# A change to a kernel

A Trainium2 kernel in Tile. Each change is traced through the code before it is run; then its result is given, and at the end why.

## The inputs

From the reference program:

~~~python
D_MODEL = 1024
BATCH = 1
SEQ = 512
DEPTH = 2
DEC_BATCH = 1
DEC_SEQ = 256
PAST_LEN = 128
HEAD_DIM = 64
N_ATT_HEADS = 8
D_ATT = N_ATT_HEADS * HEAD_DIM
D_CONV = D_MODEL - D_ATT
D_IN = 3 * D_ATT + 2 * D_CONV
CONV_KERNEL = 31
FFN_CONV_KERNEL = 3
D_FF = 2816
DILATED_PATTERNS = ((128, 1), (512, 4), (2048, 16))
N_BUCKETS = 32
REL_MAX_DIST = 1024
EPS = 1e-6
NEG = -1e30
ATT_SCALE = 1.0 / math.sqrt(HEAD_DIM)
kernel_name = "hybrid_dilated_conformer_encoder"
_drawn_inputs = setup_inputs
def setup_inputs(seed: int = 0) -> dict:
    key = jax.random.key(seed)
    ks = jax.random.split(key, 20)
    f32 = jnp.float32
    nrm = lambda k, shape, s: jax.random.normal(k, shape, f32) * s
    return {
        "x_prompt": nrm(ks[0], (BATCH, SEQ, D_MODEL), 1.0),
        "x_sample": nrm(ks[1], (DEC_BATCH, DEC_SEQ, D_MODEL), 1.0),
        "c_prompt": nrm(ks[2], (BATCH, D_MODEL), 1.0),
        "c_sample": nrm(ks[3], (DEC_BATCH, D_MODEL), 1.0),
        "rel_bias": nrm(ks[4], (N_BUCKETS, N_ATT_HEADS), 0.5),
        "norm1_g": 1.0 + nrm(ks[5], (DEPTH, D_MODEL), 0.05),
        "norm2_g": 1.0 + nrm(ks[6], (DEPTH, D_MODEL), 0.05),
        "w_ada": nrm(ks[7], (DEPTH, D_MODEL, 6 * D_MODEL), 0.5 * D_MODEL ** -0.5),
        "b_ada": nrm(ks[8], (DEPTH, 6 * D_MODEL), 0.02),
        "w_in": nrm(ks[9], (DEPTH, D_MODEL, D_IN), D_MODEL ** -0.5),
        "q_norm_g": 1.0 + nrm(ks[10], (DEPTH, HEAD_DIM), 0.05),
        "k_norm_g": 1.0 + nrm(ks[11], (DEPTH, HEAD_DIM), 0.05),
        "conv_dw_w": nrm(ks[12], (DEPTH, CONV_KERNEL, D_CONV), CONV_KERNEL ** -0.5),
        "conv_dw_b": nrm(ks[13], (DEPTH, D_CONV), 0.02),
        "conv_ln_g": 1.0 + nrm(ks[14], (DEPTH, D_CONV), 0.05),
        "conv_ln_b": nrm(ks[15], (DEPTH, D_CONV), 0.02),
        "w_out": nrm(ks[16], (DEPTH, D_MODEL, D_MODEL), D_MODEL ** -0.5),
        "w_up": nrm(ks[17], (DEPTH, D_MODEL, 2 * D_FF), D_MODEL ** -0.5),
        "ffn_dw_w": nrm(ks[18], (DEPTH, FFN_CONV_KERNEL, D_FF), FFN_CONV_KERNEL ** -0.5),
        "w_down": nrm(ks[19], (DEPTH, D_FF, D_MODEL), D_FF ** -0.5),
    }
def setup_inputs(seed=0):
    import zlib
    import numpy as np
    out = dict(_drawn_inputs(seed))
    spreads = {}
    factors = {'rel_bias': 3.025,
     'norm1_g': 4.844,
     'q_norm_g': 8.0,
     'k_norm_g': 8.0,
     'conv_dw_b': 8.0,
     'conv_ln_g': 4.951,
     'conv_ln_b': 8.0}
    for name, (base, spread) in spreads.items():
        noise = np.random.default_rng([zlib.crc32(name.encode()), seed]).standard_normal(out[name].shape)
        drawn = base * np.exp(spread * noise) if base else spread * noise
        out[name] = __import__('jax').numpy.asarray(drawn.astype(out[name].dtype))
    for name, factor in factors.items():
        out[name] = (out[name] * factor).astype(out[name].dtype)
    return out
~~~

## The kernel

This version passes the check below. Parts that the changes do not touch are left out, as marked.

~~~python
import heapq
import math
from contextlib import ExitStack
import numpy as np
import concourse.bass as bass
import concourse.tile as tile
from concourse import mybir
from concourse._compat import with_exitstack
from concourse.masks import make_identity
F32 = mybir.dt.float32
F32R = mybir.dt.float32r
AF = mybir.ActivationFunctionType
ALU = mybir.AluOpType
PSUM = bass.MemoryType.PSUM
P = 128
D = 1024
NT = 768
S0, S1 = 512, 256
GROUPS = ((0, S0), (S0, S1))
L = 2
KD = D // P
HD = 64
NH = 8
DFF = 2816
NF = DFF // P
TAPS = 31
PAD = TAPS // 2
OFF1 = S0 + PAD
UPW = NT + 3 * PAD
ACW = NT + PAD
EPS = 1e-6
BIG = 1e30
CHUNKS = (4, 4, 4, 4, 2, 4)
RAW = 5
ACT = 28
HALF = NT // 2
SEVEN = (6, 1)
SUMS_FROM = (NF, 1)
SUMS_RATE = (0.0, 1.1)
AR = 2
PAIRS = 4
ADA_MIX = (2, 20)
ADA_FFN = (2, 56)
RATES = (0.7, 0.7, 0.5, 0.8)
GAPS = (0.9, 0.9, 0.6)
AT_DELAY = (0.5, 2.5, 2.2, 2.0)
LN_DELAY = (1.6, 2.0, 1.6, 1.0)
QK_DELAY = (3.0, 2.5)
TILE_GAP = (0.8, 0.5)
SUM_DELAY = (1.0, 8.0)
SQ_DELAY = (0.0, 1.0)
LIVE = 5
NORM_ACT = True
class Times:
    def __init__(self):
        self.free = {}
        self.ready = {}
    def of(self, *aps):
        return max([self.ready.get(a.tensor.name, 0.0) for a in aps] or [0.0])
def _width(a):
    return math.prod(list(a.shape)[1:])
class Engine:
    def __init__(self, times, engine, name):
        self.t, self.e, self.name = times, engine, name
        times.free[name] = 0.0
    def cost(self, op, out, ins, kw):
        n = max(_width(out), max([_width(a) for a in ins] or [0]) if op == "tensor_reduce" else 0)
        space = any(a.space == PSUM for a in ins)
        if self.name == "DVE":
            pointer = sum(_width(a) == 1 for a in ins) > 0 and op in ("scalar_tensor_tensor",)
            rate = 0.55 if op in ("tensor_scalar", "tensor_copy", "tensor_scalar_mul") and not space and n >= 64 else 1.042
            return (n * rate + 150 + 65 * pointer + 85 * ("accum_out" in kw)) / 1e3
        if self.name == "ACT":
            fixed = 160 if space else 200
            return (n * 0.833 + fixed + 80 * (not isinstance(kw.get("scale", 1.0), float)) + 190 * ("accum_out" in kw)) / 1e3
        if self.name == "POOL":
            return 2.4 if kw.get("op") == ALU.pow else (n * 2.15 + 200) / 1e3
        return 0.0
    def __getattr__(self, op):
        f = getattr(self.e, op)
        def call(*args, par=1, **kw):
            named = [kw[k] for k in ("out", "accum_out") if isinstance(kw.get(k), bass.AP)]
            ins = [a for k, a in kw.items() if isinstance(a, bass.AP) and k not in ("out", "accum_out")]
            plain = [a for a in args if isinstance(a, bass.AP)]
            outs = named if "out" in kw else plain[:1] + named
            ins += plain if "out" in kw else plain[1:]
            r = f(*args, **kw)
            t = self.t
            start = max(t.free[self.name], t.free["PE"] if self.name != "PE" else 0.0, t.of(*ins))
            if self.name == "PE":
                if op == "transpose":
                    d, late = 0.109, 0.2
                else:
                    m = args[2] if len(args) > 2 else kw["rhs"]
                    n = _width(m)
                    d = (n * 0.4336 + 7 if m.dtype == F32R else max(n * 1.7, 200)) / 1e3 / par
                    late = 0.2
                t.free["PE"] = start + d
                end = start + d + late
            else:
                end = t.free[self.name] = start + self.cost(op, outs[0], ins, kw)
                end += 0.06
            for o in outs:
# ... lines 104 to 107 left out
def encoder(ctx: ExitStack, tc: tile.TileContext, xT, cT, rel_bias, onehot, nlog, wada, wadaT, wada_g2, bada,
# ... lines 109 to 112 left out
    V, S, G = (Engine(times, e, n) for e, n in ((nc.vector, "DVE"), (nc.scalar, "ACT"), (nc.gpsimd, "POOL")))
    pool = lambda name, bufs, **k: ctx.enter_context(tc.tile_pool(name=name, bufs=bufs, **k))
# ... lines 115 to 118 left out
    att = pool("att", 4)
# ... lines 120 to 122 left out
    def at(name):
        return act.tile([P, NT], F32R, tag="act", name=name)
    def af(name):
        return act.tile([P, NT], F32, tag="act", name=name)
    def wide(name, w, kind=F32):
        return act.tile([P, w], kind, tag="wide", name=name, bufs=5)
    def bank(name):
        return psum.tile([P, 512], F32, tag="ps", name=name)
    busy = [0]
    def tmp(name, held=True):
        busy[0] += held
        return att.tile([P, 512], F32, tag="sp", name=name, bufs=6)
    def st(name, n):
        return small.tile([P, n], F32, tag=f"s{n}", name=name)
    clock = [0.0]
    times.free["PE"] = 0.0
    seq = [0]
    due = []
    done = set()
    demand = {}
    side = {"gen": None, "gap": 1.0, "acc": 0.0}
    conv_bg = {"gen": None, "rate": 0.0, "acc": 0.0}
    def after(dt, fn):
        seq[0] += 1
        heapq.heappush(due, (clock[0] + dt, seq[0], fn))
    def task(fn, *aps):
        state = []
        def run():
            if not state:
                state.append(1)
                fn()
        after(max(times.of(*aps) - clock[0], 0.0), run)
        return run
    def run_due():
        while due and due[0][0] <= clock[0]:
            heapq.heappop(due)[2]()
    def conv_step(force=False):
        if conv_bg["gen"] is not None and (force or conv_bg["acc"] >= 0.86):
            conv_bg["acc"] -= 0.86
            if next(conv_bg["gen"], 0) == 0:
                conv_bg["gen"] = None
    def side_step():
        if side["gen"] is not None and next(side["gen"], 0) == 0:
            side["gen"] = None
    def tick(dt, main=True):
        clock[0] += dt
        times.free["PE"] = clock[0]
        run_due()
        if main:
            feed()
        if conv_bg["gen"] is not None:
            conv_bg["acc"] = min(conv_bg["acc"] + dt * conv_bg["rate"], 2.0)
            conv_step()
        if main and side["gen"] is not None:
            side["acc"] = min(side["acc"] + dt, 1.5 * side["gap"])
            if side["acc"] >= side["gap"]:
                side["acc"] -= side["gap"]
                side_step()
    def wait(*keys):
        for key in keys:
            while key not in done:
                if key in demand:
                    demand.pop(key)()
                elif due:
                    t, _, fn = heapq.heappop(due)
                    clock[0] = max(clock[0], t)
                    fn()
                elif side["gen"] is not None:
                    side_step()
                elif conv_bg["gen"] is not None:
                    conv_step(True)
                else:
                    raise RuntimeError(f"nothing left to emit for {key}")
    ident = const.tile([P, P], F32, name="ident")
    make_identity(nc, ident)
    ones = const.tile([P, 1], F32, name="ones")
    V.memset(ones, 1.0)
    mhalf = const.tile([P, 16], F32, name="mhalf")
    V.memset(mhalf, -0.5)
    sel = const.tile([P, 2], F32, name="sel")
# ... lines 203 to 206 left out
    def load_const(name, src):
        t = const.tile(list(src.shape), F32, name=name)
        nc.sync.dma_start(t, src)
        return t
    c_sb = load_const("c_sb", cT)
    sc = const.tile([P, KD, 32], F32, name="sc")
# ... lines 213 to 217 left out
    x = [const.tile([P, NT], F32, name=f"x{j}") for j in range(KD)]
    for j in range(KD):
        nc.sync.dma_start(x[j], xT[:, j, :])
    stream = []
    def ada_items(l, kind, js):
        return [("a", l, kind, j, q) for j in js for q in range(2)]
    def layer_items(l):
        mix = [w_in[l, u] for u in range(20)]
        mix += [w_out[l, u] for u in range(8)]
        ff, u0, f = [], 0, 0
        pend, later = 0, []
        for n, nk in enumerate(CHUNKS):
            hold = nk if n == len(CHUNKS) - 1 else 1
            for i in range(nk):
                ups = [w_up[l, 2 * f], w_up[l, 2 * f + 1]]
                if n < SEVEN[l]:
                    ff += [("w", a) for a in ups]
                else:
                    ff += [("A", ups[0]), ("G", ups[1]), ("S", None)] + later + [("B", None), ("R", None)]
                    later = []
                f += 1
                if i == hold - 1:
                    later = [("w", w_down[l, u0 + q]) for q in range(pend)]
                    u0 += pend
                if n < SEVEN[l] or n == len(CHUNKS) - 1 and i == nk - 1:
                    ff += later
                    later = []
            pend = nk
        ff += [("w", w_down[l, u0 + q]) for q in range(pend)]
        return [("w", a) for a in mix], ff
    def spread(items, extra, first, last):
        out, n = [], 0
        for i, it in enumerate(items):
            out.append(it)
            while n < len(extra) and i >= first + n * (last - first) / len(extra):
                out.append(extra[n])
                n += 1
        return out
# ... lines 256 to 265 left out
    def source(it):
        if it[0] == "a":
            return wada[it[3] + KD * (it[2] == 2), it[4]]
        if it[0] == "d":
            return wada_g2[it[2] - 40] if it[1] == 0 else wadaT[it[1] - 1, it[2]]
        return it[1]
    loaded = []
    state = {"item": 0, "live": 0, "n": 0, "fed": 0.0, "hold": True, "raws": 0}
    ready = []
    held = {}
    def load_ahead(most=RAW):
        while len(loaded) < len(stream):
            it = stream[len(loaded)]
            sums = any(a[0] in "AGSBR" for a in stream[state["item"]:len(loaded) + 1])
            if it[0] in "SBR":
                loaded.append(None)
                continue
            if state["raws"] >= min(most, RAW - sums):
                return
            r = wraw.tile([P, 8 * P], F32, tag="raw", name=f"raw{len(loaded)}")
            nc.sync.dma_start(r, source(it))
            loaded.append(r)
            state["raws"] += 1
    mod = [const.tile([P, 48, 2], F32, name=f"mod{l}") for l in range(L)]
    A = [const.tile([P, 2, KD, 2], F32, name=f"A{l}") for l in range(L)]
    opened = {}
    def ada_rows(ps, w, k0):
        for k in range(w.shape[1]):
            c = 32 * ((k0 + k) % 4)
            nc.tensor.matmul(ps[c:c + 32, :256], sc[:, k0 + k, :], w[:, k, :],
                             start=(k0 + k < 4), stop=(k0 + k >= 4), tile_position=(0, c))
        clock[0] += 0.13 * w.shape[1]
    def ada_columns(l, kind, j, ps):
        r = small.tile([P, 256], F32, tag="ar", name=f"ar{l}{kind}{j}", bufs=AR)
        S.activation(r, ps[:, :256], AF.Copy)
        def second():
            p2 = bank(f"adb{l}{kind}{j}")
            cols = (8 + j, j) if kind == 0 else (32 + j, 24 + j) if kind == 1 else (16 + 2 * j, 17 + 2 * j)
            for i, c in enumerate(cols):
                nc.tensor.matmul(p2[:, 2 * i:2 * i + 2], r[:, i * P:(i + 1) * P], sel, start=True, stop=True)
            for i, c in enumerate(cols):
                V.tensor_scalar_add(mod[l][:, c, :], p2[:, 2 * i:2 * i + 2], bada_sb[:, l, c:c + 1])
            if kind < 2:
                V.tensor_scalar(A[l][:, kind, j, :], mod[l][:, cols[0], :], 1.0, ng_sb[:, l, kind, j:j + 1],
                                        op0=ALU.add, op1=ALU.mult)
            clock[0] += 0.4
            done.add(("mod", l, kind, j))
        after(0.8, second)
    def ada(l, kind, j, q, r):
        if q == 0:
            opened[l, kind, j] = bank(f"ada{l}{kind}{j}")
        ps = opened[l, kind, j]
        ada_rows(ps, r.rearrange("p (k n) -> p k n", k=4), 4 * q)
        if q == 1:
            ada_columns(l, kind, j, ps)
    rows = {}
    def condition_rows():
        for g in range(2):
            t = rows[g] = att.tile([P, 1024], F32, tag="PT", name=f"cr{g}", bufs=3)
            for b in range(2):
                p = bank(f"cr{g}{b}")
                for k in range(4):
                    nc.tensor.transpose(p[:, k * P:(k + 1) * P], sc[:, 4 * b + k, g:g + 1].to_broadcast([P, P]), ident)
                S.activation(t[:, 512 * b:512 * b + 512], p, AF.Copy)
        rows["out"] = att.tile([P, 1024], F32, tag="PT", name="cro", bufs=3)
    def ada_dots(l, t, r):
        if not rows:
            condition_rows()
        for g in range(2):
# ... lines 335 to 347 left out
    def consume():
# ... lines 349 to 362 left out
        else:
# ... lines 364 to 366 left out
            if it[0] == "B":
                state["live"] -= 1
                held["b"] = True
                hi, lo = (whl.tile([P, 4 * P], F32R, tag=f"{c}b", name=f"w{c}{n}", bufs=1) for c in "hl")
            else:
                hi = whl.tile([P, 8 * P], F32R, tag="hi", name=f"wh{n}")
                lo = whl.tile([P, 8 * P], F32R, tag="lo", name=f"wl{n}")
# ... lines 374 to 381 left out
    def whole(n, r, hi, lo, freed=1):
# ... lines 383 to 385 left out
        else:
            def low():
                if n in open_low:
                    open_low.remove(n)
                    S.activation(lo, r, AF.Copy, scale=-1.0)
                    nc.gpsimd.dma_start(out=lo, in_=r, accum_op=ALU.add)
                    state["raws"] -= freed
                    load_ahead()
# ... lines 394 to 396 left out
    def in_turn(n, steps):
        left = list(steps)
        def go():
            if left:
                left.pop(0)[0]()
                if left:
                    after(max(times.of(*left[0][1]) - clock[0], 0.0), go)
        def force():
            while left:
                left.pop(0)[0]()
        low_of[n] = force
        go()
    def split(hi, lo, r):
        return [(lambda: S.activation(hi, r, AF.Copy), (r,)), (lambda: V.tensor_tensor(lo, r, hi.bitcast(F32), op=ALU.subtract), (hi,))]
    def first_block(n, r, hi, lo):
        held["a"] = r
        in_turn(n, split(hi, lo, r))
    def sums(n, r, hi, lo):
        a, g = held["a"], held["g"]
        s = held["s"] = wraw.tile([P, 8 * P], F32, tag="raw", name=f"sum{n}")
        state["raws"] += 1
        def add():
            V.tensor_tensor(s[:, :512], g[:, :512], g[:, 512:], op=ALU.add)
            V.tensor_tensor(s[:, 512:], s[:, :512], a[:, :512], op=ALU.subtract)
        held["sums"] = n
        in_turn(n, [(add, ())] + split(hi, lo, s))
    def last_block(n, r, hi, lo):
        held["last"] = n
        in_turn(n, split(hi[:, :512], lo[:, :512], held["g"][:, 512:]))
# ... lines 426 to 430 left out
        def add():
            V.tensor_tensor(g[:, :512], a[:, :512], g[:, :512], op=ALU.subtract)
            V.tensor_tensor(g[:, 512:], a[:, 512:], s[:, 512:], op=ALU.subtract)
        def freed():
            V.tensor_tensor(lo, g, hi.bitcast(F32), op=ALU.subtract)
            state["raws"] -= 3
            load_ahead()
        in_turn(n, [(add, ())] + split(hi, lo, g)[:1] + [(freed, (hi,))])
    def feed():
        if not state["hold"] and state["item"] < len(stream) and clock[0] - state["fed"] >= (1.3 if stream[state["item"]][0] in "wad" else 0.6):
            kind = stream[state["item"]][0]
            if kind in "adG" or kind == "B" and not held.get("b") or kind != "B" and state["live"] < PAIRS and len(ready) < (2 if kind == "w" and stream[state["item"] - 1][0] in "wad" else 4):
                consume()
    def unit():
        while not ready:
            consume()
        u = ready.pop(0)
        if u[2] in low_of:
            low_of.pop(u[2])()
        return u[:2]
    def release(n=1):
        state["live"] -= n
    def kslices(u):
        return [(u[0][:, k * P:(k + 1) * P], u[1][:, k * P:(k + 1) * P]) for k in range(8)]
    def three(ps, wh, wl, xh, xl, first, last):
        nc.tensor.matmul(ps, wl, xh, start=first, stop=False)
        nc.tensor.matmul(ps, wh, xl, start=False, stop=False)
        nc.tensor.matmul(ps, wh, xh, start=False, stop=last)
    def span(g):
        o, w = GROUPS[g]
        return slice(o, o + w)
# ... lines 462 to 474 left out
    def rowcast(r, n, name):
        p = bank(name)
        for i in range(n):
            nc.tensor.transpose(p[:, i * P:(i + 1) * P], r[:, i:i + 1].to_broadcast([P, P]), ident)
        return p
    def rstd(p, n, scale, name):
        v = st(name + "v", 16)
        V.tensor_scalar(v[:, :n], p, scale, EPS, op0=ALU.mult, op1=ALU.add)
        r = st(name + "r", 16)
        G.tensor_tensor(r[:, :n], v[:, :n], mhalf[:, :n], op=ALU.pow)
        return r
# ... lines 486 to 489 left out
        held = {}
        def add(j):
            sq = tmp(f"sq{tag}{j}", False)
            S.activation(sq[:, :w], x[j][:, span(g)], AF.Square)
            after(SQ_DELAY[1], lambda: gather(j, sq))
        def gather(j, sq):
            if j > 0:
                V.tensor_tensor(sq[:, :w], held["sq"][:, :w], sq[:, :w], op=ALU.add)
            held["sq"] = sq
            if j == KD - 1:
                after(SUM_DELAY[g], sums)
        def sums():
            p = bank(f"ns{tag}")
            for i in range(n):
                nc.tensor.matmul(p[:, i:i + 1], held["sq"][:, i * P:(i + 1) * P], ones, start=True, stop=True)
            clock[0] += 0.2 * n
            r = rstd(p[:, :n], n, 1.0 / D, f"n{tag}")
            after(0.9, lambda: cast(r))
        def cast(r):
            rb = rowcast(r, n, f"nb{tag}")
            clock[0] += 0.11 * n
            for j in range(KD):
                after(0.3 + TILE_GAP[g] * j, lambda j=j: tile_of(j, rb))
        def tile_of(j, rb):
            if hs[j] is None:
                hs[j] = (at(f"h{l}{h}_{j}h"), at(f"h{l}{h}_{j}l"))
            wait(("mod", l, h, j))
            modulate(l, h, j, (g,), hs[j], (rb[:, :w],), G)
# ... lines 518 to 532 left out
    def accumulate(l, gate, ot, g, ps):
        V.scalar_tensor_tensor(x[ot][:, span(g)], ps, mod[l][:, gate + ot, g:g + 1], x[ot][:, span(g)],
                                       op0=ALU.mult, op1=ALU.add)
    def part(l, gate, xs, name):
        nk = len(xs)
        for q in range(nk):
            u = kslices(unit())
            for i in range(8 // nk):
                ot = q * (8 // nk) + i
                (ps,) = product([u[i * nk:(i + 1) * nk]], xs, f"{name}_{ot}")
                for g in range(2):
                    accumulate(l, gate, ot, g, ps[g])
            release()
    def last_part(l, gate, xs, name, nxt, need=None):
        us = []
        for g, (o, w) in enumerate(GROUPS):
            if need:
                wait((need, g))
            add = nxt and square_sums(*nxt[:2], g, nxt[2])
            for ot in range(KD):
                if g == 0 and ot % 2 == 0:
                    us.append(kslices(unit()))
                ps = bank(f"{name}_{ot}{g}")[:, :w]
                for k in range(4):
                    three(ps, *us[ot // 2][4 * (ot % 2) + k], xs[k - 4][0][:, span(g)], xs[k - 4][1][:, span(g)], k == 0, k == 3)
                    tick(3 * (w / 2400 + 0.003))
                accumulate(l, gate, ot, g, ps)
                if nxt:
                    after(SQ_DELAY[0], lambda add=add, ot=ot: add(ot))
                else:
                    nc.sync.dma_start(yT[:, ot, span(g)], x[ot][:, span(g)])
                if g == 1 and ot % 2:
                    release()
    def setup():
        c = {}
        c["qkg"] = qkg_sb
        c["cw"] = load_const("cw_sb", conv_w)
        c["cv"] = load_const("cv_sb", conv_v)
        c["fw"] = load_const("fw_sb", ffn_w)
        qs = const.tile([P, L], F32, name="qs_sb")
        V.tensor_scalar_mul(qs, c["qkg"][:, :, 0], -1.0 / math.sqrt(HD))
        c["qs"] = qs
        return c
    bt = dram.tile([NH, 1024], F32, name="bt")
    def bias_by_distance():
        rb_sb = const.tile([32, NH], F32, name="rb_sb")
# ... lines 579 to 584 left out
            def half(b=b, oh=oh, nl=nl):
                p = bank(f"bt{b}")
                nc.tensor.matmul(p[:NH, :], rb_sb, oh[:32, :512], start=True, stop=True)
                V.scalar_tensor_tensor(nl[:NH, :512], p[:NH, :], -1.0, nl[:NH, :512], op0=ALU.mult, op1=ALU.add)
                nc.sync.dma_start(bt[:, b * 512:(b + 1) * 512], nl[:NH, :512])
            after(12.0 + b, half)
    tables = []
    def bias_table(l, h):
        t = att.tile([P, 896], F32, tag="G", name=f"G{l}_{h}", bufs=3)
        a = bt[h:h + 1, :]
        nc.sync.dma_start(t, bass.AP(tensor=a.tensor, offset=a.offset, ap=[[1, P], [1, 896]]))
        tables.append(t)
    def backward(a):
        (ps, pn), (fs, fn) = a.ap
        return bass.AP(tensor=a.tensor, offset=a.offset + fs * (fn - 1), ap=[[ps, pn], [-fs, fn]])
    def mixer(l, K, hs, nxt):
# ... lines 601 to 607 left out
        def gate_tile(i, pv, pg):
            up[i] = wide(f"up{l}_{i}", UPW)
            nc.gpsimd.memset(up[i][:, 0:PAD], 0.0)
            nc.gpsimd.memset(up[i][:, PAD + S0:OFF1 + PAD], 0.0)
            nc.gpsimd.memset(up[i][:, UPW - PAD:UPW], 0.0)
            for g, (o, w) in enumerate(GROUPS):
                sg = tmp(f"sg{l}{i}{g}", False)
                S.activation(sg[:, :w], pg[g], AF.Sigmoid)
                o2 = PAD + (OFF1 if g else 0)
                V.tensor_tensor(up[i][:, o2:o2 + w], pv[g], sg[:, :w], op=ALU.mult)
            done.add(("up", i))
# ... lines 619 to 632 left out
        def mean(i):
            p = bank(f"lm{l}{i}")
            for c in range(6):
                o = c * P if c < 4 else OFF1 + (c - 4) * P
                nc.tensor.matmul(p[:, c:c + 1], acc[i][:, o:o + P], ones, start=True, stop=True)
            clock[0] += 1.1
            if i == 0:
                V.tensor_scalar_mul(mu[:, :6], p[:, :6], 1.0 / 512)
            else:
                V.scalar_tensor_tensor(mu[:, :6], p[:, :6], 1.0 / 512, mu[:, :6], op0=ALU.mult, op1=ALU.add)
            if i == 3:
                after(0.4, lambda: centre(0))
# ... lines 645 to 651 left out
            def one(i):
                if i < 4:
                    z = acc[i][:, o2:o2 + w]
                    V.tensor_tensor(z, z, mb[:, :w], op=ALU.subtract)
                    sq.append(tmp(f"ls{l}{g}{i}", False))
                    S.activation(sq[i][:, :w], z, AF.Square)
                if i > 1:
                    V.tensor_tensor(sq[i - 1][:, :w], sq[i - 2][:, :w], sq[i - 1][:, :w], op=ALU.add)
                if i < 4:
                    after(LN_DELAY[0] * n / 4, lambda: one(i + 1))
                else:
                    after(LN_DELAY[1], lambda: variance(g, sq[3]))
            one(0)
        def variance(g, sq):
            o, w = GROUPS[g]
            n = w // P
            p2 = bank(f"lv{l}{g}")
            for a in range(n):
                nc.tensor.matmul(p2[:, a:a + 1], sq[:, a * P:(a + 1) * P], ones, start=True, stop=True)
            r = rstd(p2[:, :n], n, 1.0 / 512, f"lr{l}{g}")
            clock[0] += 0.2 * n
            if g == 0:
                after(0.5, lambda: centre(1))
            after(LN_DELAY[2], lambda: scale_shift(g, r))
# ... lines 676 to 713 left out
        def values(hh):
            for hp in (2 * hh, 2 * hh + 1):
                vt[hp] = af(f"v{l}_{hp}")
            def evacuate(pr, ps):
                for i in range(2):
                    S.activation(vt[2 * hh + i][:, pr * 256:(pr + 1) * 256].rearrange("p (a n) -> p a n", a=2),
                                         ps.rearrange("p (a n) -> p a n", a=2)[:, :, i * P:(i + 1) * P], AF.Copy)
            tokens(hh, "v", evacuate)
            done.add(("v", hh))
# ... lines 723 to 732 left out
                def moments():
                    ss = st(f"hs{tag}", 16)
                    V.tensor_reduce(out=ss[:, :8], in_=heads(sq), op=ALU.add, axis=mybir.AxisListType.X)
                    busy[0] -= 1
                    r = rstd(ss[:, :8], 8, 1.0 / HD, f"hr{tag}")
                    after(QK_DELAY[0], lambda: scale(r))
                def scale(r):
                    qn = tmp(f"hn{tag}")
                    V.tensor_tensor(heads(qn), heads(ps), r[:, :8].unsqueeze(2).to_broadcast([P, 8, HD]), op=ALU.mult)
                    after(QK_DELAY[1], lambda: turn(qn))
# ... lines 743 to 757 left out
        def attention():
# ... lines 759 to 768 left out
            def start(n):
# ... lines 770 to 779 left out
                den = small.tile([P, 1], F32, tag="den", name=f"den{tag}")
                def soft():
                    sp = hold["sp"] = tmp(f"sp{tag}")
                    B = tables[base + 2 * hp + s]
                    c0 = 384 - P * i
                    V.tensor_tensor_reduce(out=sp[:, :w], in0=ps[:, :w], in1=backward(B[:, 896 - c0 - w:896 - c0]),
                                                   op0=ALU.add, op1=ALU.min, scale=1.0, scalar=3e38, accum_out=nm)
                    S.activation(sp[:, :w], sp[:, :w], AF.Exp, scale=-1.0, bias=nm, accum_out=den)
                    if last[2 * hp + s] == n and 2 * hp + s + 3 < NH:
                        bias_table(l, 2 * hp + s + 3)
                    after(AT_DELAY[1], normal)
                def normal():
                    sp = hold["sp"]
                    V.reciprocal(den, den)
                    if NORM_ACT:
                        S.activation(sp[:, :w], sp[:, :w], AF.Copy, scale=den)
                    else:
                        V.tensor_scalar_mul(sp[:, :w], sp[:, :w], den)
                    after(AT_DELAY[2], turn)
                def turn():
                    sp = hold["sp"]
                    busy[0] -= 1
                    if qi == 0:
                        pts[hp, g, qh, s] = att.tile([P, 4, 256], F32, tag="PT", name=f"PT{tag}", bufs=3)
                    PT = pts[hp, g, qh, s]
# ... lines 805 to 839 left out
        conv_bg["gen"] = conv_taps()
# ... lines 841 to 869 left out
        for i in range(2 - l, 4):
# ... lines 871 to 874 left out
            gate_tile(i, pv, pg)
        conv_bg["rate"] = RATES[1]
        values(0)
        qk(0, 0)
        qk(0, 1)
        side["gen"] = attention()
        conv_bg["rate"] = RATES[2]
        side["gap"] = GAPS[0]
        qk(1, 0)
# ... lines 884 to 889 left out
        wait(("att", 2), ("att", 3))
        conv_bg["rate"] = RATES[3]
        part(l, 16, cat[2:4], f"pb{l}")
        wait(("conv", 0))
        last_part(l, 16, cat, f"pc{l}", nxt, "conv")
    def ffn(l, K, hs, nxt):
        key = ("h", l, 1)
        def hidden(f, ua, ug):
            gc = af(f"gc{l}_{f}")
            hi, lo = at(f"hh{l}_{f}"), at(f"hl{l}_{f}")
            for g, (o, w) in enumerate(GROUPS):
                z = gc[:, o:o + w]
                w0, w1, w2 = (K["fw"][:, l, f, t:t + 1] for t in range(3))
                S.activation(z, ug[g], AF.Copy, scale=w1)
                V.scalar_tensor_tensor(z[:, 1:], ug[g][:, :w - 1], w0, z[:, 1:], op0=ALU.mult, op1=ALU.add)
                V.scalar_tensor_tensor(z[:, :w - 1], ug[g][:, 1:], w2, z[:, :w - 1], op0=ALU.mult, op1=ALU.add)
                S.activation(z, z, AF.Gelu_apprx_tanh)
                V.tensor_tensor(z, ua[g], z, op=ALU.mult)
            S.activation(hi, gc, AF.Copy)
            G.tensor_tensor(lo, gc, hi.bitcast(F32), op=ALU.subtract)
            return hi, lo
        blocks = {}
        def column(k, c):
            sl = slice(c * HALF, (c + 1) * HALF)
            return hs[k][0][:, sl], hs[k][1][:, sl]
        def token_sums():
            def home(i):
                if i < 5:
                    return wide(f"ts{l}_{i}", NT, F32R)
                if i < 8:
                    return att.tile([P, NT], F32R, tag="G", name=f"ts{l}_{i}", bufs=3)
                if i < 11:
                    return att.tile([P, NT], F32R, tag="PT", name=f"ts{l}_{i}", bufs=3)
                return None
            def keep(i, k, t):
                b = home(4 * i + k)
                if b is None:
                    hi, lo = (att.tile([P, 512], F32R, tag="sp", name=f"ts{l}_{c}", bufs=6)[:, :HALF] for c in "hl")
                else:
                    hi, lo = b[:, :HALF], b[:, HALF:]
                blocks[i, k] = (hi, lo)
                S.activation(hi, t, AF.Copy)
                V.tensor_tensor(lo, t, hi.bitcast(F32), op=ALU.subtract)
            def minus(p, q, name):
                t, u = (tmp(f"{c}{name}", False)[:, :HALF] for c in "tu")
                V.tensor_tensor(t, p[0].bitcast(F32), q[0].bitcast(F32), op=ALU.subtract)
                yield 1
                V.tensor_tensor(u, p[1].bitcast(F32), q[1].bitcast(F32), op=ALU.subtract)
                yield 1
                V.tensor_tensor(t, t, u, op=ALU.add)
                yield 1
                return t
            for k in range(4):
                t = yield from minus(column(k, 1), column(k, 0), f"s1{l}{k}")
                keep(0, k, t)
                yield 1
                p = column(k + 4, 1)
                u = tmp(f"s2{l}{k}", False)[:, :HALF]
                V.tensor_tensor(u, p[0].bitcast(F32), t, op=ALU.subtract)
                yield 1
                V.tensor_tensor(u, u, p[1].bitcast(F32), op=ALU.add)
                yield 1
                keep(1, k, u)
                yield 1
            while any(it[0] == "d" for it in stream[state["item"]:]):
                yield 1
            for k in range(4):
                t = yield from minus(column(k + 4, 1), column(k, 1), f"s3{l}{k}")
                keep(2, k, t)
                yield 1
        def last_sums():
            for k in range(4):
                t, u = (tmp(f"{c}4{l}{k}", False)[:, :HALF] for c in "tu")
                p, q, to = column(k + 4, 0), blocks[1, k], column(k, 1)
                V.tensor_tensor(t, p[0].bitcast(F32), q[0].bitcast(F32), op=ALU.subtract)
                V.tensor_tensor(u, p[1].bitcast(F32), q[1].bitcast(F32), op=ALU.subtract)
                V.tensor_tensor(t, t, u, op=ALU.add)
                S.activation(to[0], t, AF.Copy)
                V.tensor_tensor(to[1], t, to[0].bitcast(F32), op=ALU.subtract)
        def seven(f):
            tag = f"{l}_{f}"
            def add(ps, u, half, xs, first):
                for k in range(4):
                    b = slice((4 * half + k) * P, (4 * half + k + 1) * P)
                    for m, (p, q) in enumerate(((1, 0), (0, 1), (0, 0))):
                        nc.tensor.matmul(ps, u[p][:, b], xs[k][q], start=first and k == 0 and m == 0, stop=k == 3 and m == 2,
                                         skip_group_check=True)
                    tick(3 * (HALF / 2400 + 0.003))
            b11, b21, b22 = ([column(k + 4 * i, c) for k in range(4)] for i, c in ((0, 0), (1, 0), (1, 1)))
            t1, t2, t3 = ([blocks[i, k] for k in range(4)] for i in range(3))
            t4 = [column(k, 1) for k in range(4)]
            left, right = slice(0, HALF), slice(HALF, NT)
            w0, w1, w2 = (K["fw"][:, l, f, t:t + 1] for t in range(3))
            zs = []
            o = {}
            def into(to, bank_, plus):
                if plus is None:
                    S.activation(to, bank_, AF.Copy)
                else:
                    V.tensor_tensor(to, bank_, plus, op=ALU.add)
            def scaled(g):
                c, w = GROUPS[g]
                z = tmp(f"gz{tag}{g}", False)[:, :w]
                o["gz", g] = z
                S.activation(z, o["gv"][:, c:c + w], AF.Copy, scale=w1)
                chain(f"t{g}", lambda: taps(g), z)
            def taps(g):
                c, w = GROUPS[g]
                z, gv = o["gz", g], o["gv"]
                V.scalar_tensor_tensor(z[:, 1:], gv[:, c:c + w - 1], w0, z[:, 1:], op0=ALU.mult, op1=ALU.add)
                V.scalar_tensor_tensor(z[:, :w - 1], gv[:, c + 1:c + w], w2, z[:, :w - 1], op0=ALU.mult, op1=ALU.add)
                chain(f"e{g}", lambda: gelu(g), z)
            def gelu(g):
                S.activation(o["gz", g], o["gz", g], AF.Gelu_apprx_tanh)
            tail = []
            def chain(name, fn, *aps):
                tail.append(task(fn, *aps))
            def settle():
                while tail:
                    tail.pop(0)()
            def times_gelu():
                settle()
                for g, (c, w) in enumerate(GROUPS):
                    V.tensor_tensor(o["av"][:, c:c + w], o["av"][:, c:c + w], o["gz", g], op=ALU.mult)
            def ends():
                hi, lo = at(f"hh{tag}"), at(f"hl{tag}")
                S.activation(hi, o["av"], AF.Copy)
                G.tensor_tensor(lo, o["av"], hi.bitcast(F32), op=ALU.subtract)
                o["out"] = (hi, lo)
            def written(*names):
                for n in names:
                    times.ready[o[n].tensor.name] = clock[0] + 0.25
            def first():
                o["x"], o["y"], o["z"] = (bank(f"{c}{tag}")[:, :HALF] for c in "xyz")
                o["a"] = unit()
                add(o["x"], o["a"], 0, b11, True)
                written("x")
                o["av"] = af(f"av{tag}")
                o["s1"] = task(lambda: into(o["av"][:, left], o["x"], None), o["x"])
            def second():
                add(o["y"], o["a"], 1, b21, True)
                release()
                written("y")
                o["s1"]()
                o["c11"] = task(lambda: into(o["av"][:, left], o["y"], o["av"][:, left]), o["y"])
            def third():
                o["s"] = unit()
                o["s1"]()
                add(o["x"], o["s"], 1, t2, False)
                written("x")
                o["s2"] = task(lambda: into(o["av"][:, right], o["x"], None), o["x"])
            def fourth():
                add(o["z"], o["s"], 0, t1, True)
                release()
                written("z")
                o["s2"]()
                o["b"], o["r"] = unit(), unit()
                add(o["x"], o["r"], 0, t3, False)
                written("x")
                o["gv"] = af(f"gv{tag}")
                def both():
                    into(o["gv"][:, left], o["x"], None)
                    o["c22"] = task(lambda: into(o["gv"][:, right], o["z"], o["gv"][:, left]), o["gv"])
                o["s3"] = task(both, o["x"])
            def fifth():
                o["c11"]()
                add(o["y"], o["b"], 0, t4, True)
                held["b"] = False
                written("y")
                o["s3"]()
                o["c22"]()
                o["c21"] = task(lambda: into(o["gv"][:, left], o["y"], o["gv"][:, left]), o["y"])
            def sixth():
                o["c22"]()
                add(o["z"], o["r"], 1, b22, False)
                release()
                written("z")
                o["c21"]()
                for g in range(2):
                    scaled(g)
                o["c12"] = task(lambda: into(o["av"][:, right], o["z"], o["av"][:, right]), o["z"])
            def last():
                o["c12"]()
                def one():
                    times_gelu()
                    o["e2"] = task(ends, o["av"])
                o["e1"] = task(one, *[o["gz", g] for g in range(2)], o["av"])
            def out():
                o["e1"]()
                o["e2"]()
                return o["out"]
# ... lines 1081 to 1083 left out
        hid = []
        waiting = []
        def finish(n, i, last):
            nonlocal pend, hid
            nk = CHUNKS[n]
            if i == (nk if n == len(CHUNKS) - 1 else 1) - 1 and pend:
                part(l, 40, [h() for h in pend], f"pd{l}_{n}")
            hid.append(last)
            if i == nk - 1:
                pend, hid = hid, []
        before = None
        for n, nk in enumerate(CHUNKS):
            if n == SEVEN[l]:
                while conv_bg["gen"] is not None:
                    conv_step(True)
                last_sums()
            for i in range(nk):
                if f == SUMS_FROM[l]:
                    conv_bg.update(gen=token_sums(), rate=SUMS_RATE[l], acc=0.0)
                if n >= SEVEN[l]:
                    step = seven(f)
                    step[0]()
                    if before:
                        before[2][4]()
                    step[1]()
                    if before:
                        before[2][5]()
                    step[2]()
                    if before:
                        before[2][6]()
                        finish(*before[:2], before[2][7])
                    step[3]()
                    if before:
                        before[2][7]()
                    before = (n, i, step)
                else:
                    if f == 0:
                        us = [kslices(unit()) for _ in range(2)]
# ... lines 1122 to 1124 left out
                        (a,) = product([kslices(unit())], hs, f"a{l}_{f}")
                        release()
                        (g,) = product([kslices(unit())], hs, f"g{l}_{f}")
                        release()
                    pair = hidden(f, a, g)
                    finish(n, i, lambda pair=pair: pair)
                f += 1
        if before:
            before[2][4]()
            before[2][5]()
            before[2][6]()
            finish(*before[:2], before[2][7])
        last_part(l, 40, [h() for h in pend], f"pe{l}", nxt)
    first = []
    def load_first(n):
        while len(first) < min(KD, n):
            j = len(first)
            parts = []
            for q, (k0, k1) in enumerate(((0, 3), (3, 6), (6, 8))):
                t = af(f"ad0{j}{q}").rearrange("p (k n) -> p k n", k=3)
                nc.sync.dma_start(t[:, :k1 - k0, :], wada0[j, k0:k1].rearrange("k p n -> p k n"))
                parts.append((t[:, :k1 - k0, :], k0))
            first.append(parts)
    def ada_first(j):
        load_first(j + 5)
        ps = bank(f"ada00{j}")
        for t, k0 in first[j]:
            ada_rows(ps, t, k0)
        ada_columns(0, 0, j, ps)
# ... lines 1154 to 1158 left out
    def first_norm():
        sq = None
        for j in range(KD):
            t = af(f"sq{j}")
            S.activation(t, x[j], AF.Square)
            if sq is not None:
                V.tensor_tensor(t, sq, t, op=ALU.add)
            sq = t
        p = bank("ns00")
        for i in range(6):
            nc.tensor.matmul(p[:, i:i + 1], sq[:, i * P:(i + 1) * P], ones, start=True, stop=True)
        r = rstd(p[:, :6], 6, 1.0 / D, "n00")
        ada_first(0)
# ... lines 1172 to 1176 left out
    def first_tile(j, rb):
        wait(("mod", 0, 0, j))
        hs[j] = (at(f"h00_{j}h"), at(f"h00_{j}l"))
        modulate(0, 0, j, range(2), hs[j], [rb[:, span(g)] for g in range(2)], V)
# ... lines 1181 to 1185 left out
    K = setup()
# ... lines 1187 to 1192 left out
def _bucket(rel):
    n = -rel
    half = 16
    ret = (n < 0).astype(np.int32) * half
    n = np.abs(n)
    max_exact = half // 2
    large = max_exact + (np.log(np.maximum(n, 1) / max_exact) / np.log(1024 / max_exact)
                         * (half - max_exact)).astype(np.int32)
    large = np.minimum(large, half - 1)
    return (ret + np.where(n < max_exact, n, large)).astype(np.int32)
def _distance_constants():
    d = 511 - np.arange(1024)
    onehot = np.zeros((32, 1024), np.float32)
    onehot[_bucket(d), np.arange(1024)] = 1.0
    count = np.zeros(1024, np.int64)
    for window, dil in ((128, 1), (512, 4), (2048, 16)):
        count += (d % dil == 0) & (np.abs(d) <= (window // (2 * dil)) * dil)
    nlog = np.where(count > 0, -np.log(np.maximum(count, 1)), BIG).astype(np.float32)
    return onehot, np.ascontiguousarray(np.broadcast_to(nlog, (NH, 1024)))
def _tiles(w, nk, nn):
    l, k, n = w.shape
    w = w.reshape(l, k // (P * nk), nk, P, n // nn, nn)
    return np.ascontiguousarray(w.transpose(0, 4, 1, 3, 2, 5)).reshape(l, n // nn, k // (P * nk), P, nk * nn)
def _parts(w, chunks):
    out, k0 = [], 0
    for nk in chunks:
        no = 8 // nk
        c = w[:, k0 * P:(k0 + nk) * P].reshape(L, nk, P, nk, no, P)
        out.append(c.transpose(0, 3, 2, 4, 1, 5).reshape(L, nk, P, 8 * P))
        k0 += nk
    return np.ascontiguousarray(np.concatenate(out, 1))
def _layout(i):
# ... lines 1225 to 1264 left out
def kernel(**inputs):
# ... lines 1266 to 1269 left out
    for name, a in _layout(inputs).items():
        arrays[f"in_{name}"] = a
        args.append(nc.dram_tensor(f"in_{name}", a.shape, mybir.dt.from_np(a.dtype), kind="ExternalInput").ap())
    args.append(nc.dram_tensor("out_y", (P, KD, NT), F32, kind="ExternalOutput").ap())
# ... lines 1274 to 1279 left out
~~~

## The check

Each version is built for the chip and then run in the instruction-level simulator with its race detector on. The run must end, and the outputs must be finite and agree with the reference within bounds. A version can fail by a data race, a semaphore race, a deadlock, NaN or inf, wrong values, a read of memory that it has not written, or a refusal by the build. The simulator fills memory that was never written with NaN and refuses most reads of bytes that still belong to an earlier tile. Tile gives a tile its slot at its first write; tiles of one tag take their slots in the order in which the code first writes them, while other ready work may be reordered; a deadlock over slots is found when the kernel is built. The race detector takes semaphore waits and drains, with what follows from them, as order. Queue order serves between TensorE's matmuls and transposes, except in the row-tile case below; on another engine it does not order a compute instruction's write after an earlier compute instruction's read, whatever the distance. It also counts as data races, when nothing orders them, two engines on one PSUM bank and 32-partition quadrant, reads included; two matmuls from different row tiles of one tiling mode into one bank and quadrant; and two Pool instructions in which different Q7 cores both read or both write the same 16 partitions, the cores being counted from each operand's start partition. A wait on an engine's compute instruction covers its earlier compute instructions. Most reads of SBUF or PSUM bytes last written under another tensor's name are refused, padding included.

## Change 1, to the kernel above

~~~diff
--- before.py
+++ after.py
@@ -33,10 +33,12 @@
 CHUNKS = (4, 4, 4, 4, 2, 4)
 RAW = 5
 ACT = 28
+EARLY = 3.0
+NEAR = 0.8
 HALF = NT // 2
-SEVEN = (6, 1)
+SEVEN = (NF + 1, 6)
 SUMS_FROM = (NF, 1)
-SUMS_RATE = (0.0, 1.1)
+SUMS_RATE = (0.6, 0.75)
 AR = 2
 PAIRS = 4
 ADA_MIX = (2, 20)
@@ -86,7 +88,7 @@
             ins += plain if "out" in kw else plain[1:]
             r = f(*args, **kw)
             t = self.t
-            start = max(t.free[self.name], t.free["PE"] if self.name != "PE" else 0.0, t.of(*ins))
+            start = max(t.free[self.name], t.free["PE"] - EARLY if self.name != "PE" else 0.0, t.of(*ins))
             if self.name == "PE":
                 if op == "transpose":
                     d, late = 0.109, 0.2
@@ -138,6 +140,7 @@
     times.free["PE"] = 0.0
     seq = [0]
     due = []
+    near = [0.0]
     done = set()
     demand = {}
     side = {"gen": None, "gap": 1.0, "acc": 0.0}
@@ -154,7 +157,7 @@
         after(max(times.of(*aps) - clock[0], 0.0), run)
         return run
     def run_due():
-        while due and due[0][0] <= clock[0]:
+        while due and due[0][0] <= clock[0] + near[0]:
             heapq.heappop(due)[2]()
     def conv_step(force=False):
         if conv_bg["gen"] is not None and (force or conv_bg["acc"] >= 0.86):
@@ -230,7 +233,7 @@
             hold = nk if n == len(CHUNKS) - 1 else 1
             for i in range(nk):
                 ups = [w_up[l, 2 * f], w_up[l, 2 * f + 1]]
-                if n < SEVEN[l]:
+                if f < SEVEN[l]:
                     ff += [("w", a) for a in ups]
                 else:
                     ff += [("A", ups[0]), ("G", ups[1]), ("S", None)] + later + [("B", None), ("R", None)]
@@ -239,7 +242,7 @@
                 if i == hold - 1:
                     later = [("w", w_down[l, u0 + q]) for q in range(pend)]
                     u0 += pend
-                if n < SEVEN[l] or n == len(CHUNKS) - 1 and i == nk - 1:
+                if f <= SEVEN[l] or n == len(CHUNKS) - 1 and i == nk - 1:
                     ff += later
                     later = []
             pend = nk
@@ -957,15 +960,20 @@
                 t = yield from minus(column(k + 4, 1), column(k, 1), f"s3{l}{k}")
                 keep(2, k, t)
                 yield 1
-        def last_sums():
-            for k in range(4):
-                t, u = (tmp(f"{c}4{l}{k}", False)[:, :HALF] for c in "tu")
-                p, q, to = column(k + 4, 0), blocks[1, k], column(k, 1)
-                V.tensor_tensor(t, p[0].bitcast(F32), q[0].bitcast(F32), op=ALU.subtract)
-                V.tensor_tensor(u, p[1].bitcast(F32), q[1].bitcast(F32), op=ALU.subtract)
-                V.tensor_tensor(t, t, u, op=ALU.add)
+        def last_sums(k=0):
+            t, u = (tmp(f"{c}4{l}{k}", False)[:, :HALF] for c in "tu")
+            p, q, to = column(k + 4, 0), blocks[1, k], column(k, 1)
+            V.tensor_tensor(t, p[0].bitcast(F32), q[0].bitcast(F32), op=ALU.subtract)
+            V.tensor_tensor(u, p[1].bitcast(F32), q[1].bitcast(F32), op=ALU.subtract)
+            V.tensor_tensor(t, t, u, op=ALU.add)
+            def high():
                 S.activation(to[0], t, AF.Copy)
+                waiting.append(task(low, to[0]))
+            def low():
                 V.tensor_tensor(to[1], t, to[0].bitcast(F32), op=ALU.subtract)
+                if k < 3:
+                    last_sums(k + 1)
+            waiting.append(task(high, t))
         def seven(f):
             tag = f"{l}_{f}"
             def add(ps, u, half, xs, first):
@@ -1052,6 +1060,8 @@
                     o["c22"] = task(lambda: into(o["gv"][:, right], o["z"], o["gv"][:, left]), o["gv"])
                 o["s3"] = task(both, o["x"])
             def fifth():
+                while waiting:
+                    waiting.pop(0)()
                 o["c11"]()
                 add(o["y"], o["b"], 0, t4, True)
                 held["b"] = False
@@ -1093,19 +1103,21 @@
                 pend, hid = hid, []
         before = None
         for n, nk in enumerate(CHUNKS):
-            if n == SEVEN[l]:
-                while conv_bg["gen"] is not None:
-                    conv_step(True)
-                last_sums()
             for i in range(nk):
+                if f == SEVEN[l]:
+                    while conv_bg["gen"] is not None:
+                        conv_step(True)
+                    near[0] = NEAR
                 if f == SUMS_FROM[l]:
                     conv_bg.update(gen=token_sums(), rate=SUMS_RATE[l], acc=0.0)
-                if n >= SEVEN[l]:
+                if f >= SEVEN[l]:
                     step = seven(f)
                     step[0]()
                     if before:
                         before[2][4]()
                     step[1]()
+                    if f == SEVEN[l]:
+                        last_sums()
                     if before:
                         before[2][5]()
                     step[2]()
@@ -1134,6 +1146,7 @@
             before[2][5]()
             before[2][6]()
             finish(*before[:2], before[2][7])
+        near[0] = 0.0
         last_part(l, 40, [h() for h in pend], f"pe{l}", nxt)
     first = []
     def load_first(n):
~~~

### Trace

1. The diff in order.
- Constants: `EARLY = 3.0` and `NEAR = 0.8` are new. `SEVEN` goes from chunk numbers (6, 1) to f numbers (23, 6). `SUMS_RATE` becomes (0.6, 0.75).
- `Engine.call`: the modelled start uses `t.free["PE"] - EARLY`.
- `near = [0.0]` is a new list; `run_due` pops whatever is due within `near[0]`.
- `layer_items`: the tests become `f < SEVEN[l]` and, after `f += 1`, `f <= SEVEN[l]`.
- `last_sums` becomes a chain of tasks `high`/`low` over k, queued on `waiting`. It touches tag "sp", `blocks[1, k]` and the right halves of `hs[0..3]`.
- `fifth` drains `waiting`.
- `ffn` loop: the switch moves to f == 6. `near` is set there and cleared before `last_part`.

2. Layer 0. `SEVEN[0]` = 23 while f runs 0 to 21 (4+4+4+4+2+4 = 22). So `f < 23` always holds, and after the increment f is at most 22, so `f <= 23` holds. The old test `n < 6` held for all six chunks as well. The item list is unchanged and `seven` is never entered. `SUMS_FROM[0]` = 22 is never reached, so rate 0.6 is idle.

3. Layer 1 item order. Does the stream match what the loop takes?
- f = 0..5 give two "w" items each. At n=1, i=0 (f=4), `pend` is 4, so `later` gets four w_down tiles. f is then 5, and `5 <= 6` emits them at once.
- The loop at f=4 takes two units, then `finish(1, 0, ...)` calls `part` with four pairs: 8//4 = 2 outputs per unit, four units. They match.
- At index 5, f becomes 6 and `6 <= 6` holds with `later` empty.
- Index 6 gives A G S B R; f becomes 7 and `later` is kept, empty.
- Index 8 (n=2, i=0) sets `later` to four tiles, which come out inside index 9 between S and B.
- The loop at f=9 takes A in step 0 and S in step 2, then `finish` for f=8 takes the four, and step 3 takes B and R. The order agrees.
- At the last index, 21, `i == nk - 1` emits the remainder and the last `pend` follows. The loop ends with `finish` for f=21 and then `last_part`, as that order needs.

4. Mixed chunk 1. f=4 and f=5 append plain pairs to `hid` at once. f=6 has `before = None`, so its `finish` comes at f=7 and that of f=7 at f=8, where i = 3 = nk-1 makes `pend = hid` with four entries in order. Each entry is callable: the lambda returns the pair and `out` returns `o["out"]`. `part` at f=9 evaluates `step[7]` of f=7, whose tasks run once by their `state` list. The count is four.

5. Can the loop `while conv_bg["gen"] is not None: conv_step(True)` spin at f == 6? `token_sums` yields while a "d" item is left in the stream, and a forced step consumes no item. The spread is in lines left out. The old code met the same loop at f=4 and finished, so every "d" had gone by then, after the eight "w" items of f=0..3. That prefix is unchanged, and the new loop comes after eight more items (four ups and four downs). It ends. The slower rate only lengthens the spread, and the forced drain completes all twelve blocks before `seven(6)`.

6. The moved in-place write. `last_sums` writes `to = column(k, 1)`, the right half of `hs[k]` for k = 0..3, which held input data. Does anything later still want the old data?
- Plain products of f = 0..5 and all `token_sums` readers are emitted before f=6 starts.
- In `seven`, `b11` is `column(k, 0)`, `b21` is `column(k+4, 0)`, `b22` is `column(k+4, 1)`; t1 to t3 are blocks. Only `t4` is `column(k, 1)`, read in `fifth`.
- The call comes at f=6 after step 1, and the first `fifth` is f=6's, run at f=7 after step 0.

No reader of the old data follows, and no reader of the new data precedes the drain.

7. Does the drain cover all four k? `waiting` starts as [high0]. If high0 has run by the heap, the list is [high0, low0]: popping high0 does nothing and low0 runs `last_sums(1)`, which appends high1. If nothing has run, popping high0 appends low0, and so on. Each `low` with k < 3 appends the next `high`, so the list is empty only after low3. `while waiting` closes it on both paths. `waiting` is defined in `ffn` before any call.

8. The "sp" slots. Six exist and `blocks[2, 3]` holds two, because `home(11)` is None. The chain holds t and u for one k only, since k+1 starts inside `low` after the last read of t. That is four. The gz tiles of f=6 come in `sixth`, after the drain in `fifth`, needing two. Tokens' tmp uses all precede f=6. The tag never needs a seventh.

9. The "act" slots, 28. `hs` takes 16. At f=4, the pairs of chunk 0 (8) plus gc, hi, lo make 27. At f=6: 16 + 4 + av + gv = 22. The tightest point is f=9: 16 + 8 + av8 + av9 = 26 once gv8 is read by `taps`, plus hi, lo of f=8 = 28; gv9 is written after `part` has read the eight. It fits exactly, with each release hanging on instructions already emitted.

10. PSUM. Two overlapping f hold up to x, y, z each, and `product` adds two banks; the new chain opens none. The interleaving of steps is untouched.

11. `near` and `EARLY` make tasks emit sooner. Could a task emit before its data is written in program order? `s1` is created after `add(o["x"], ...)` is emitted; `third` forces `s1` before adding into x again; `fourth` forces `s2` before t3 goes into x; `fifth` forces `c22` before `c21` overwrites gv left; `sixth` forces `c22` before b22 adds into z. `one` is created after `c12` is forced, and `settle` runs the taps and gelu first. Creation order closes each, whatever the clock says, and Tile draws the waits from it.

12. Does earlier running break the weight splits? `in_turn` keeps its list order, and `unit` forces what is left through `low_of`. Its raw counters move with the steps. The bodies of `consume` and `whole` are partly left out and cannot be judged.

13. Bits in a bank. x opens with start at its first matmul; later adds use start=False on the same columns, so the PSUM bits of the Trainium skill stay set and they accumulate. The z bank does likewise with t1 and then b22. In `seven`, no two groups are open in one bank at once.

14. Operands. The `high`/`low` bodies are the old `last_sums` instructions: ACT copies SBUF to F32R and VectorE subtracts SBUF operands starting at partition 0. They are legal. With two more f done by plain products, rounding can only shrink.

15. Weighing. No fault was found. The riskiest access is the late overwrite of `column(k, 1)`, closed by `while waiting: waiting.pop(0)()` ahead of `add(o["y"], o["b"], 0, t4, True)`. The remaining doubt is a slot deadlock from the altered emission times in unseen code. The forecast is a pass.

Verdict before the run: it passes the check (chance of passing: 82 in 100).

### Result

The version passed the check. It also gave the right result on a Trainium2 chip.

## Why change 1 passed

A near version deadlocked:

~~~text
DeadlockException: Deadlock detected!
Tile u413_13604 (needed by I-13606, InstTensorTensor from kernel.py::89) is waiting for a slot of tag 'sp' of pool 'att' (bufs=6); all of that tag's slots are held by t410_13588, t411_13593, t412_13598, t413_13603, ts1_h_12926, ts1_l_12927.
If the tiles on a line above must be live at the same time, raise bufs= for their tag or give some of them another tag.
  line 1285, in kernel: with tile.TileContext(nc) as tc:
~~~

From that version to this one:

~~~diff
--- before.py
+++ after.py
@@ -39,5 +39,5 @@
 SEVEN = (NF + 1, 6)
 SUMS_FROM = (NF, 1)
-SUMS_RATE = (0.6, 1.1)
+SUMS_RATE = (0.6, 0.75)
 AR = 2
 PAIRS = 4
@@ -961,16 +961,18 @@
                 keep(2, k, t)
                 yield 1
-        def last_sums():
-            for k in range(4):
-                t, u = (tmp(f"{c}4{l}{k}", False)[:, :HALF] for c in "tu")
-                p, q, to = column(k + 4, 0), blocks[1, k], column(k, 1)
-                V.tensor_tensor(t, p[0].bitcast(F32), q[0].bitcast(F32), op=ALU.subtract)
-                V.tensor_tensor(u, p[1].bitcast(F32), q[1].bitcast(F32), op=ALU.subtract)
-                V.tensor_tensor(t, t, u, op=ALU.add)
-                low = lambda t=t, to=to: V.tensor_tensor(to[1], t, to[0].bitcast(F32), op=ALU.subtract)
-                def high(t=t, to=to, low=low):
-                    S.activation(to[0], t, AF.Copy)
-                    waiting.append(task(low, to[0]))
-                waiting.append(task(high, t))
+        def last_sums(k=0):
+            t, u = (tmp(f"{c}4{l}{k}", False)[:, :HALF] for c in "tu")
+            p, q, to = column(k + 4, 0), blocks[1, k], column(k, 1)
+            V.tensor_tensor(t, p[0].bitcast(F32), q[0].bitcast(F32), op=ALU.subtract)
+            V.tensor_tensor(u, p[1].bitcast(F32), q[1].bitcast(F32), op=ALU.subtract)
+            V.tensor_tensor(t, t, u, op=ALU.add)
+            def high():
+                S.activation(to[0], t, AF.Copy)
+                waiting.append(task(low, to[0]))
+            def low():
+                V.tensor_tensor(to[1], t, to[0].bitcast(F32), op=ALU.subtract)
+                if k < 3:
+                    last_sums(k + 1)
+            waiting.append(task(high, t))
         def seven(f):
             tag = f"{l}_{f}"
~~~

The riskiest place is tag "sp", which has `bufs=6`. By the time the right halves of `hs[0..3]` are rebuilt, `home(11)` has returned None, so `ts1_h` and `ts1_l` hold two slots. They stay live because `blocks[2, 3]` is one of the operands in `t3`. Four slots remain.

The near version wrote t and u for all four k before any deferred `high` or `low` was emitted. Each u could be freed by its add, but t410, t411 and t412 still had later readers. With t413 they filled the four slots, and u413 had none. The message lists exactly these six holders. The lines that would free a t come after u413's subtract in the emitted code, and the build found that the wait could not end.

Here `if k < 3:` / `last_sums(k + 1)` stands inside `low`, after the last read of t. Only one t and one u are needed at once: 2 + 2 = 4 of six slots. `while waiting:` in `fifth` finishes the chain before `t4` is read, and the two gz tiles come later, in `sixth`.

The rule comes from the check's text and the message: a tile takes its slot at its first write, in code order within a tag. The changed rate 0.75 does not appear to matter, since `conv_step(True)` drains the generator first; it was not run separately.

The trace in hindsight. The forecast was right. Step 8 decided it: the two held tiles of `blocks[2, 3]` plus one t and one u make four of six slots. Step 7 showed that the chain ends, and step 6 that `t4` is read after it.

Step 9's "The tightest point is f=9" is false as a single point: f=13, 17 and 21 also reach 28. At f=21 the sum is 16 + 4 + 4 + av20 + av21 + hi20 + lo20 = 28. Step 14's "rounding can only shrink" was not established by the code.

Steps 5, 10 and 12 rested partly on left-out lines (the spread of "d" items, the bank count, `consume` and `whole`). The pass settles the slot-deadlock doubt of step 15 for this version; the chip run also gave the right result.

To carry over. When a loop's work is split into deferred tasks, count the temporaries of all iterations that are written before the first deferred reader is emitted, and add the long-lived tiles under the same tag. Starting the next iteration from the last reader keeps that count to one iteration's.
